# A change to a kernel

A Trainium2 kernel in Tile. Each change is traced through the code before it is run; then its result is given, and at the end why.

## The inputs

From the reference program:

~~~python
D_MODEL = 2048
BATCH = 1
SEQ = 512
DEPTH = 2
GRID_W = 64
CTX_LEN = 256
D_MIX = D_MODEL
MLA_V = 128
MLA_NOPE = 128
MLA_ROPE = 64
MLA_W = D_MIX // 2
MLA_HEADS = MLA_W // MLA_V
MLA_Q_RANK = 512
MLA_KV_RANK = 256
MLA_SCALE = (MLA_NOPE + MLA_ROPE) ** -0.5
MLA_QB = 128
LRU_W = D_MIX // 4
LRU_BLOCKS = 8
LRU_BW = LRU_W // LRU_BLOCKS
LRU_CONV = 4
LRU_C = 8.0
RET_HEADS = 4
RET_DH = 128
RET_W = RET_HEADS * RET_DH
RET_CHUNK = 128
RET_K_SCALE = RET_DH ** -0.5
ROPE_BASE = 10000.0
LN_EPS = 1e-5
RMS_EPS = 1e-6
ALPHA = (2 * DEPTH) ** 0.25
BETA = (8 * DEPTH) ** -0.25
SPLITS = (MLA_Q_RANK, MLA_KV_RANK, MLA_ROPE, MLA_W,
          LRU_W, LRU_W,
          RET_W, RET_W, RET_W, RET_W)
MIX_IN = sum(SPLITS)
kernel_name = 'hybrid_mla_rglru_retention_dit'
_drawn_inputs = setup_inputs
def setup_inputs(seed: int = 0) -> dict:
    key = jax.random.key(seed)
    ks = jax.random.split(key, 22)
    f32 = jnp.float32
    nrm = lambda k, shape, s: jax.random.normal(k, shape, f32) * s
    L = DEPTH
    u = jax.random.uniform(ks[17], (L, 2, LRU_W), f32, 0.9, 0.999)
    a0 = u ** (1.0 / LRU_C)
    lru_lambda = jnp.log(a0) - jnp.log1p(-a0)
    gamma0 = 1.0 - 2.0 ** (-5.0 - jnp.arange(RET_HEADS, dtype=f32))
    ret_decay = jnp.log(gamma0) - jnp.log1p(-gamma0) + nrm(ks[18], (L, 2, RET_HEADS), 0.05)
    return {
        'x': nrm(ks[0], (BATCH, SEQ, D_MODEL), 1.0),
        'c': nrm(ks[1], (BATCH, D_MODEL), 1.0),
        'ctx': nrm(ks[2], (BATCH, CTX_LEN, D_MODEL), 1.0),
        'c_ctx': nrm(ks[3], (D_MODEL,), 1.0),
        'w_ada': nrm(ks[4], (L, D_MODEL, 3 * D_MODEL), 0.5 * D_MODEL ** -0.5),
        'b_ada': nrm(ks[5], (L, 3 * D_MODEL), 0.02),
        'w_in': nrm(ks[6], (L, D_MODEL, MIX_IN), D_MODEL ** -0.5),
        'mla_q_norm_g': 1.0 + nrm(ks[7], (L, MLA_Q_RANK), 0.02),
        'mla_kv_norm_g': 1.0 + nrm(ks[8], (L, MLA_KV_RANK), 0.02),
        'mla_w_uq': nrm(ks[9], (L, MLA_Q_RANK, MLA_HEADS * (MLA_NOPE + MLA_ROPE)), MLA_Q_RANK ** -0.5),
        'mla_w_ukv': nrm(ks[10], (L, MLA_KV_RANK, MLA_HEADS * (MLA_NOPE + MLA_V)), MLA_KV_RANK ** -0.5),
        'lru_conv_w': nrm(ks[11], (L, LRU_CONV, LRU_W), LRU_CONV ** -0.5),
        'lru_conv_b': nrm(ks[12], (L, LRU_W), 0.02),
        'lru_w_r': nrm(ks[13], (L, 2, LRU_BLOCKS, LRU_BW, LRU_BW), LRU_BW ** -0.5),
        'lru_b_r': nrm(ks[14], (L, 2, LRU_W), 0.02),
        'lru_w_i': nrm(ks[15], (L, 2, LRU_BLOCKS, LRU_BW, LRU_BW), LRU_BW ** -0.5),
        'lru_b_i': nrm(ks[16], (L, 2, LRU_W), 0.02),
        'lru_lambda': lru_lambda,
        'ret_decay': ret_decay,
        'w_out': nrm(ks[19], (L, D_MIX, D_MODEL), BETA * D_MIX ** -0.5),
        'ln_g': 1.0 + nrm(ks[20], (L, D_MODEL), 0.02),
        'ln_b': nrm(ks[21], (L, D_MODEL), 0.02),
    }
def setup_inputs(seed=0):
    import zlib
    import numpy as np
    out = dict(_drawn_inputs(seed))
    spreads = {}
    factors = {'ctx': 3.165,
     'b_ada': 3.589,
     'mla_q_norm_g': 8.0,
     'mla_kv_norm_g': 8.0,
     'mla_w_uq': 8.0,
     'mla_w_ukv': 3.19,
     'lru_conv_b': 5.293,
     'lru_w_r': 3.268,
     'lru_b_r': 21.718,
     'lru_b_i': 8.0,
     'ret_decay': 21.992}
    for name, (base, spread) in spreads.items():
        noise = np.random.default_rng([zlib.crc32(name.encode()), seed]).standard_normal(out[name].shape)
        drawn = base * np.exp(spread * noise) if base else spread * noise
        out[name] = __import__('jax').numpy.asarray(drawn.astype(out[name].dtype))
    for name, factor in factors.items():
        out[name] = (out[name] * factor).astype(out[name].dtype)
    return out
~~~

## The kernel

This version passes the check below. Parts that the changes do not touch are left out, as marked.

~~~python
import math
from contextlib import ExitStack
import numpy as np
import concourse.bacc as bacc
import concourse.bass as bass
import concourse.tile as tile
from concourse import bass_utils, mybir
from concourse._compat import with_exitstack
F32 = mybir.dt.float32
F32R = mybir.dt.float32r
AF = mybir.ActivationFunctionType
OP = mybir.AluOpType
AX = mybir.AxisListType
P = 128
D = 2048
NK = D // P
DEPTH = 2
T_LAT = 512
T_CTX = 256
GRID_W = 64
ALPHA = (2 * DEPTH) ** 0.25
LN_EPS = 1e-5
RMS_EPS = 1e-6
MLA_SCALE = (128 + 64) ** -0.5
RET_SCALE = 128 ** -0.5
ROPE_BASE = 10000.0
TX = 1408
LATE = 8
EARLY = (5, 6)
SPLIT = 5
POOL = (1, 3, 4, 6, 7)
SLACK = [1.9, 0.3, -0.3, -0.5, 2.5]
RING = (16, 16, 16, 14, 12, 12, 8, 8)
KEEP = {"l": 10, "c": 4}
RANK = (2, 1, 0, 3)
ROOM = 1.8
NT = {"l": T_LAT, "c": T_CTX}
OFF = {"l": 0, "c": 512}
YORD = [8, 9, 10, 11, 12, 13, 14, 15, 0, 1, 2, 3, 4, 5, 6, 7]
PAR = {}
_n = 0
# ... lines 42 to 45 left out
NPAR = _n
RET_PERM = np.array([(m // 32) * 64 + b * 32 + m % 32
# ... lines 48 to 63 left out
def mcols(kind, j):
    c = COL0[kind]
    if kind in ("ret_q", "ret_k"):
        return c + j * P + RET_PERM
    return c + j * P + np.arange(P)
@with_exitstack
def hybrid_kernel(ctx: ExitStack, tc: tile.TileContext, a, out_l):
    nc = tc.nc
    ep = ctx.enter_context
    cst = ep(tc.tile_pool(name="cst", bufs=1))
    wst = ep(tc.tile_pool(name="wst", bufs=3))
    whl = ep(tc.tile_pool(name="whl", bufs=5))
    adp = ep(tc.tile_pool(name="adp", bufs=3))
    bigp = ep(tc.tile_pool(name="bigp", bufs=2))
    lp = ep(tc.tile_pool(name="lp", bufs=48))
    cp = ep(tc.tile_pool(name="cp", bufs=50))
    smp = ep(tc.tile_pool(name="smp", bufs=2))
    psA = ep(tc.tile_pool(name="psA", bufs=2, space=bass.MemoryType.PSUM))
    psB = ep(tc.tile_pool(name="psB", bufs=4, space=bass.MemoryType.PSUM))
    dr = ep(tc.tile_pool(name="dr", bufs=1, space=bass.MemoryType.DRAM))
    names = iter(range(10 ** 9))
    def nm(s):
        return f"{s}_{next(names)}"
    def LT(dt=F32):
        return lp.tile([P, 512], dt, name=nm("L"), tag="L")
    def CT(dt=F32):
        return cp.tile([P, 256], dt, name=nm("C"), tag="C")
    def ST(s, dt=F32):
        return LT(dt) if s == "l" else CT(dt)
    def BIG():
        return bigp.tile([P, 1552], F32, name=nm("big"), tag="big")
    def SM(w, tag, bufs=2):
        return smp.tile([P, w], F32, name=nm(tag), tag=tag, bufs=bufs)
# ... lines 97 to 100 left out
    def key(v):
        n = v.tensor.name
        return (n, v.offset) if n in halved else n
    def elems(v):
        return int(np.prod(v.shape[1:]))
    class Engine:
        def __init__(self, ns, fixed, per):
            self.ns, self.fixed, self.per, self.free, self.func = ns, fixed, per, 0.0, None
        def note(self, o, ins, func=None):
            ks = [key(v) for v in ins]
            t = max([clk[0], self.free, touch.get(key(o), 0.0)] + [ready.get(k, 0.0) for k in ks])
            t += self.fixed + self.per * max([elems(o)] + [elems(v) for v in ins])
            if func not in (None, AF.Copy, AF.Identity, AF.Square):
                func = AF.Exp if func == AF.Tanh else func
                t += 0.0 if func == self.func else 1.3
                self.func = func
            self.free = t
            ready[key(o)] = touch[key(o)] = t + 0.15
            for k in ks:
                touch[k] = max(touch.get(k, 0.0), t)
        def __getattr__(self, name):
            f = getattr(self.ns, name)
            def call(o, *a, **k):
                self.note(o, [v for v in (*a, *k.values()) if hasattr(v, "tensor")],
                          a[1] if name == "activation" else None)
                return f(o, *a, **k)
            return call
    V = Engine(nc.vector, 0.07, 0.00104)
    S = Engine(nc.scalar, 0.1, 0.00085)
    G = Engine(nc.gpsimd, 0.15, 0.0021)
    dma_free = [0.0]
    def fetch(o, i):
        nc.sync.dma_start(o, i)
        dma_free[0] = max(dma_free[0], clk[0]) + elems(o) * 512 / 360e3
        ready[key(o)] = dma_free[0] + 2.2
    act = S.activation
    tt = V.tensor_tensor
    ts = V.tensor_scalar
    stt = V.scalar_tensor_tensor
    def copyA(o, i):
        act(o, i, AF.Copy)
    def psum(pool, w, tag):
        t = pool.tile([P, w], F32, name=nm("p" + tag.lower()), tag=tag)
        touch[key(t)] = touch.get(ring[tag].pop(0), 0.0)
        ring[tag].append(key(t))
        return t
    def PA():
        return psum(psA, 1024, "A")
    def PB():
        return psum(psB, 512, "B")
    def pe_note(o, ins, dur):
        t = max([clk[0], 0.0 if key(o) in ready else touch.get(key(o), 0.0)]
                + [ready.get(key(v), 0.0) for v in ins])
        clk[0] = t + dur
        ready[key(o)] = clk[0] + 0.2
        for v in ins:
            touch[key(v)] = max(touch.get(key(v), 0.0), clk[0])
    def mm(o, w, r, **kw):
        n = r.shape[-1]
        full = r.dtype == F32
        pe_note(o, (w, r), max(n, 32) * (4 if full else 1) / 2400 / (4 if full and w.shape[-1] <= 32 else 1))
        nc.tensor.matmul(o, w, r, **kw)
    def transpose(o, i, k=P):
        pe_note(o, (i,), 0.11)
        nc.tensor.transpose(o, i, ident[0:k, 0:k])
    def pair(s):
        return ST(s, F32R), ST(s, F32R)
    def split(hi, lo, src):
        copyA(hi, src)
        tt(lo, src, hi.bitcast(F32), op=OP.subtract)
    def split_task(srcs):
        r = {s: pair(s) for s in srcs}
        for s in srcs:
            copyA(r[s][0], srcs[s])
        yield [r[s][0] for s in srcs]
        for s in srcs:
            tt(r[s][1], srcs[s], r[s][0].bitcast(F32), op=OP.subtract)
        return r
    class Weights:
        def __init__(self, srcs, packed):
            self.srcs, self.packed, self.n, self.st, self.hl = srcs, packed, 0, {}, {}
        def load(self, i):
            if i < len(self.srcs) and i not in self.st:
                st = wst.tile([P, 1024], F32, name=nm("ws"), tag="ws")
                fetch(st, self.srcs[i])
                self.st[i] = st
        def high(self, i):
            if i < 2 * len(self.srcs) and i not in self.hl:
                self.load(i // 2)
                hi = whl.tile([P, 512], F32R, name=nm("wh"), tag="wh")
                lo = whl.tile([P, 512], F32R, name=nm("wl"), tag="wl", bufs=4)
                o = (i % 2) * 512
                src = self.st[i // 2][:, o:o + 512]
                if i // 2 in self.packed:
                    src = src.rearrange("p (n k c) -> p n k c", n=2, c=64)
                    copyA(self.part(hi, 0), src[:, 0])
                else:
                    copyA(hi, src)
                self.hl[i] = [hi, lo, src]
        def low(self, i):
            if i in self.hl and self.hl[i][2] is not None:
                hi, lo, src = self.hl[i]
                if i // 2 in self.packed:
                    copyA(self.part(lo, 0), src[:, 1])
                    for n, t in enumerate((hi, lo)):
                        tt(self.part(t, 1), src[:, n], self.part(t, 0).bitcast(F32), op=OP.subtract)
                else:
                    tt(lo, src, hi.bitcast(F32), op=OP.subtract)
                self.hl[i][2] = None
        def part(self, t, n):
            return t.rearrange("p (k n c) -> p k n c", n=2, c=64)[:, :, n]
        def prepare(self, i):
            for k in range(5):
                self.high(i + k)
                if k < 4:
                    self.low(i + k)
        def get(self):
            i = self.n
            self.n += 1
            self.prepare(i)
            self.load((i + 5) // 2)
            self.load((i + 7) // 2)
            return self.hl.pop(i)[:2]
    bg, later, lanes = [], [], []
    done = set()
    banks = [4]
    def take(n):
        while banks[0] < n:
            yield 0.3
        banks[0] -= n
    def give(n):
        banks[0] += n
    def spawn(g, alone=False, behind=None):
        bg.append([g, clk[0], alone, behind])
    def defer(d, f):
        later.append((clk[0] + d, f))
    def when(d):
        if d is None:
            return clk[0]
        if isinstance(d, (int, float)):
            return clk[0] + d
        if isinstance(d, (list, tuple)):
            return max(when(v) for v in d)
        return ready.get(key(d), 0.0)
    def resume(lst, t):
        try:
            t[1] = when(next(t[0]))
        except StopIteration:
            lst.remove(t)
    agenda = []
    busy = [False]
    def step():
        while later and later[0][0] <= clk[0]:
            later.pop(0)[1]()
        if agenda:
            agenda[0].go(False)
            if agenda[0].done():
                agenda.pop()
        for t in list(bg[:1 if any(t[2] for t in bg[:2]) else 2]):
            for _ in range(4):
# ... lines 261 to 265 left out
    def flush():
        while later:
            later.pop(0)[1]()
    def drain():
        while bg:
            clk[0] += 0.5
            step()
    def mm3(pss, wa, wb, xs, first, last, pause=None):
        for ps, (xh, xl) in zip(pss, xs):
            mm(ps, wa, xh, start=first, stop=False)
            mm(ps, wa, xl, start=False, stop=False)
        if pause:
            pause()
        for ps, (xh, xl) in zip(pss, xs):
            mm(ps, wb, xh, start=False, stop=last)
    ident = cst.tile([P, P], F32, name="ident")
    fetch(ident, a["ident"])
    cvec = cst.tile([P, NK, 2], F32, name="cvec")
    fetch(cvec, a["cc"])
    par = cst.tile([P, DEPTH, NPAR], F32, name="par")
    fetch(par, a["par"])
    ones = cst.tile([P, P], F32, name="ones")
    V.memset(ones, 1.0 / P)
    one32 = cst.tile([P, 32], F32, name="one32")
    V.memset(one32, 1.0)
    cond = LT().rearrange("p (k c) -> p k c", c=32)
    V.memset(cond, 0.0)
    cond2 = cst.tile([P, NK, 2], F32, name="cond2")
    act(cond2, cvec, AF.Silu)
    V.tensor_copy(cond[:, :, 0:2], cond2)
    lns = cst.tile([P, 1], F32, name="lns")
    V.memset(lns, math.log(RET_SCALE))
    tiny = cst.tile([P, 1], F32, name="tiny")
    V.memset(tiny, 1e-35)
    ada = [cst.tile([P, 48, 2], F32, name=f"ada{l}") for l in range(DEPTH)]
    GB = [cst.tile([P, 2, 2, NK], F32, name=f"gb{l}") for l in range(DEPTH)]
    spt = cst.tile([P, 16 * DEPTH], F32, name="spt")
    def pv(l, k, i, n=1):
        o = PAR[k][0] + i
        return par[:, l, o:o + n]
    class Ada:
        def __init__(self, order):
            self.todo = [(cbs, n, q) for cbs in order for n in range(len(cbs)) for q in range(8)]
            self.w, self.n, self.nl = {}, 0, 0
        def load(self, i, slot):
            while self.nl < min(i, len(self.todo)):
                cbs, n, q = self.todo[self.nl]
                w = slot()
                fetch(w, a["wada"][cbs[n], :, q * 512:(q + 1) * 512])
                self.w[self.nl] = w
                self.nl += 1
        def steps(self, slot, ahead):
            cbs = self.todo[self.n][0]
            bank = PB()
            ps, pt = bank[:, 0:256], bank[:, 256:512]
            for n in range(len(cbs)):
                for q in range(0, 8, 2):
                    self.load(self.n + ahead, slot)
                    for g in range(4):
                        w = self.w[self.n + g // 2]
                        mm(ps[32 * g:32 * g + 32, n * 256:n * 256 + 256], cond[:, 2 * q + g, :],
                           w[:, (g % 2) * 256:(g % 2) * 256 + 256], start=(q == 0), stop=(q == 6),
                           tile_position=(0, 32 * g))
                    for _ in range(2):
                        self.w.pop(self.n)
                        self.n += 1
                    self.load(self.n + ahead, slot)
                    yield 0
            ev = LT()[:, 0:256]
            copyA(ev, ps)
            yield 3
            for k in range(2 * len(cbs)):
                transpose(pt[:, k * P:(k + 1) * P], ev[:, k * P:(k + 1) * P])
            yield 0
            for n, cb in enumerate(cbs):
                v = pt[:, n * 256:n * 256 + 256].rearrange("p (k g r) -> p k r g", k=2, g=4)[:, :, 0:2, :]
                o = ada[0][:, 2 * cb:2 * cb + 2, :]
                V.tensor_reduce(o, v, axis=AX.X, op=OP.add)
                tt(o, o, pv(0, "b_ada", 2 * cb, 2).unsqueeze(2).to_broadcast([P, 2, 2]), op=OP.add)
    def ada_rest(blocks):
        todo = [(i, k) for i in range(len(blocks)) for k in range(NK)]
        w = {}
        def load(n):
            if n < len(todo):
                i, k = todo[n]
                w[n] = adp.tile([P, 512], F32, name=nm("aw"), tag="aw")
                fetch(w[n], a["wadb"][i, k])
        for n in range(3):
            load(n)
        yield w[0]
        for i, (l, b) in enumerate(blocks):
            cs = 1 if l == DEPTH - 1 and b >= 8 else 2
            acc = [adp.tile([P, 512], F32, name=nm("acc"), tag=f"acc{c}", bufs=1) for c in range(cs)]
            for k in range(NK):
# ... lines 360 to 367 left out
                del w[n]
                load(n + 3)
                if n + 1 in w:
                    yield w[n + 1]
# ... lines 372 to 380 left out
            n = 64 * cs
            copyA(acc[0][0:n, 0:256], ps[0:n, 0:256])
            give(1)
            yield acc[0]
# ... lines 385 to 401 left out
    def g_block(j, n):
        ts(GB[0][:, :, 0, j:j + n], ada[0][:, 16 + j:16 + j + n, :].rearrange("p k i -> p i k"), 1.0, None, op0=OP.add)
    def b_block(j, n):
        V.tensor_copy(GB[0][:, :, 1, j:j + n], ada[0][:, j:j + n, :].rearrange("p k i -> p i k"))
    def gb_block(l, j, n):
        for i in range(2):
            G = GB[l][:, i, 0, j:j + n]
            B = GB[l][:, i, 1, j:j + n]
            sc = ada[l][:, 16 + j:16 + j + n, i]
            sh = ada[l][:, j:j + n, i]
            ts(G, sc, 1.0, None, op0=OP.add)
            tt(B, G, pv(l - 1, "ln_b", j, n), op=OP.mult)
            tt(B, B, sh, op=OP.add)
            tt(G, G, pv(l - 1, "ln_g", j, n), op=OP.mult)
    def gt_block(l, cs):
        ts(ada[l][:, 32:48, 0:cs], ada[l][:, 32:48, 0:cs], 1.0 / ALPHA, None, op0=OP.mult)
        done.add(("gt", l))
# ... lines 419 to 424 left out
        tt(e3, v, q3, op=OP.min)
# ... lines 426 to 429 left out
        tt(s, s, e, op=OP.mult)
        tt(r, s, s, op=OP.mult)
# ... lines 432 to 437 left out
        tt(acc, acc, s, op=OP.mult)
        ts(q, q, 0.0, None, op0=OP.max)
        tt(spt, q, acc, op=OP.add)
    def rsq(v, w):
        r, t = SM(w, "rsq_r"), SM(w, "rsq_t")
        act(t, v, AF.Sqrt)
        yield t
        V.reciprocal(r, t)
        tt(t, r, r, op=OP.mult)
        tt(t, t, v, op=OP.mult)
        ts(t, t, -0.5, 1.5, op0=OP.mult, op1=OP.add)
        tt(r, r, t, op=OP.mult)
        return r
    def fold(src, T):
        n = T // P
        ps = PB()
        for t in range(n):
            transpose(ps[:, t * P:(t + 1) * P], src[:, t * P:(t + 1) * P])
        o = SM(n, "fold")
        V.tensor_reduce(o, ps[:, :T].rearrange("p (t f) -> p t f", f=P), axis=AX.X, op=OP.add)
        return o
    def spread(col, n):
        ps = PB()
        for t in range(n):
            transpose(ps[:, t * P:(t + 1) * P], col[:, t:t + 1].to_broadcast([P, P]))
        return ps
    class Stat:
        def __init__(self, T, parts):
            self.T = T
            self.s, self.sd, self.qd, self.sq = (v[:, 0:T] for v in parts)
            self.r, self.m = self.s, self.sq
        def part(self, c):
            return Stat(c.stop - c.start, [v[:, c] for v in (self.s, self.sd, self.qd, self.sq)])
        def add(self, j, z):
            T = self.T
# ... lines 473 to 507 left out
        def norm(self, z, pool=True):
            tt(z, z, self.r, op=OP.mult)
            (G if pool else V).tensor_tensor(z, z, self.m, op=OP.subtract)
    def dram(name, n, w, dt=F32):
        return [dr.tile([P, w], dt, name=f"{name}{i}", tag=f"{name}{i}") for i in range(n)]
# ... lines 513 to 515 left out
    def store(o, i, d=2.0):
        defer(max(ready.get(key(i), 0.0) - clk[0], 0.0) + 0.2, lambda: nc.sync.dma_start(o, i))
    def spill_y(i, s, yh, yl):
        store(yd[s, "h"][i], yh.bitcast(F32))
        store(yd[s, "l"][i], yl.bitcast(F32))
    x = {}
    def xget(s, k):
        while (s, k) not in x:
            clk[0] += 0.5
            step()
        return x[s, k]
    def x_high(l, s, j, z):
        i = 0 if s == "l" else 1
        xm, (xh, xl) = ST(s), pair(s)
        ts(xm, z, GB[l][:, i, 0, j:j + 1], GB[l][:, i, 1, j:j + 1], op0=OP.mult, op1=OP.add)
        copyA(xh, xm)
        return xm, xh, xl
    def x_low(s, j, xm, xh, xl):
        tt(xl, xm, xh.bitcast(F32), op=OP.subtract)
        x[s, j] = (xh, xl)
    OUT = [[(m, "lc" if m >= LATE else "l") for m in range(NK)] + [(m, "c") for m in range(LATE)],
           [(m, "l") for m in (*range(NK), *range(NK - SPLIT, NK))]]
    wsrc, packed = [], set()
    for l in range(DEPTH):
        wsrc += [a["wing"][l, j] for j in range(8)]
        tiles = iter(range(len(mtiles(l))))
        for kind, _ in mtiles(l):
# ... lines 543 to 550 left out
    W = Weights(wsrc, packed)
    def project(xs, segs):
        ps = PA()
        o = {s: ps[:, OFF[s]:OFF[s] + NT[s]] for s in segs}
        for b in range(4):
            wh, wl = W.get()
            for kk in range(4):
                k = 4 * b + kk
                c = slice(kk * P, (kk + 1) * P)
                mm3([o[s] for s in segs], wh[:, c], wl[:, c], [xs(s, k) for s in segs], k == 0, k == NK - 1, step)
                step()
        return o
# ... lines 563 to 576 left out
    def unpack(pss, s):
        z, b = ST(s), ST(s)
        copyA(b[0:64], pss[s][64:128])
        for h in (slice(0, 64), slice(64, 128)):
            tt(z[h], pss[s][0:64], b[0:64], op=OP.add)
        return z
    SHUF = [(i + 16) % 32 for i in range(32)]
    def rope(raw, cs):
        yield raw
        sw, sh = LT(), LT()
        V.stream_shuffle(sh, raw, SHUF)
        G.tensor_tensor(sw, raw, cs[0], op=OP.mult)
        tt(sh, sh, cs[1], op=OP.mult)
        yield sw, sh
        tt(raw, sw, sh, op=OP.add)
        yield raw
    def rope_tables(k):
        t = [cst.tile([P, 512], F32, name=nm("cs"), tag=f"cs{i}") for i in range(2)]
        for i in range(2):
            fetch(t[i], a["rope"][k, i])
        return t
    def psplit(src, s):
        hl = pair(s)
        split(hl[0], hl[1], src)
        return hl
    PAD = {"l": 0, "c": 516}
    def lru_pad(pss, b, scale=None):
        G.memset(b[:, 0:2], 0.0)
        G.memset(b[:, 514:518], 0.0)
        G.memset(b[:, 774:776], 0.0)
        for s in "lc":
            o = b[:, PAD[s] + 2:PAD[s] + 2 + NT[s]]
            if scale:
                tt(o, pss[s], scale[s], op=OP.mult)
            else:
                copyA(o, pss[s])
    def lru(l, j, pad, gate, segs):
        st = LT()
# ... lines 615 to 630 left out
        HALF = [slice(0, 64), slice(64, 128)]
# ... lines 632 to 708 left out
    def silu_tiles(pss):
        r = {}
        for s, ps in pss.items():
            r[s] = ST(s)
            act(r[s], ps, AF.Silu)
        return r
    def raw_tiles(pss):
        r = {}
        for s, ps in pss.items():
            r[s] = ST(s)
            copyA(r[s], ps)
        return r
# ... lines 721 to 734 left out
    def ret_qk_evac(pss):
        r = {}
        for s, ps in pss.items():
            if s == "l":
                r[s] = LT()
                copyA(r[s], ps)
            else:
                r[s] = psplit(ps, s)
        return r
    def ret_rope(t, cs):
        yield from rope(t["l"], cs)
        t.update((yield from split_task({"l": t["l"]})))
        yield t["l"][1]
        t["ok"] = True
    def ret_vt(raw, v):
        for s, z in list(raw.items()):
            yield z
            yield from take(1)
            pt = PB()
            for t in range(NT[s] // P):
                transpose(pt[:, t * P:(t + 1) * P], z[:, t * P:(t + 1) * P])
            yield pt
            v.update((yield from split_task({s: pt[:, :NT[s]]})))
            give(1)
        yield v["l"][1], v["c"][1]
        v["ok"] = True
    tbusy = [False]
    def ret_head(l, h, q, k, v, gate, segs):
# ... lines 763 to 765 left out
        T = yield from ret_decay(l, h)
# ... lines 767 to 780 left out
            def pv_out(last):
                i, p, v = pend.pop(0)
                for a, b in ((0, 0), (0, 1), (1, 0)):
                    mm(po[:, :n], v[a], p[b], start=(i == 0 and a + b == 0), stop=(last and a == 1))
# ... lines 785 to 873 left out
    def kr_task(t, cs, kr):
        yield from rope(t["l"], cs)
        kr.update((yield from split_task({"l": t["l"]})))
        kr["c"] = t["c"]
    def small_proj(w, off, xs, segs, pause):
        ps = PA()
        n = len(xs)
        wh, wl = w
        for k in range(n):
            c = slice(off + k * P, off + (k + 1) * P)
            mm3([ps[:, OFF[s]:OFF[s] + NT[s]] for s in segs], wh[:, c], wl[:, c],
                [xs[k][s] for s in segs], k == 0, k == n - 1)
            pause()
        return {s: ps[:, OFF[s]:OFF[s] + NT[s]] for s in segs}
    KEYS = [("l", 0), ("l", 1), ("l", 2), ("l", 3), ("c", 0), ("c", 1)]
    class Attention:
        def __init__(self, l, qn, kvn, kr, cs, qsegs, yl):
            self.qn, self.kvn, self.kr, self.cs, self.qsegs = qn, kvn, kr, cs, qsegs
            self.prj = [{} for _ in range(4)]
            self.units = []
            for pr in range(4):
                for i in range(2):
                    for s in qsegs:
                        share = {}
                        self.units += [Unit(self, pr, i, s, hf, share, yl if pr == 3 else None)
                                       for hf in range(NT[s] // 256)]
            self.steps = [(pr, n) for pr in range(4) for n in range(8)]
            self.iS, self.iT, self.iV = (0, 0), (0, 0), 0
            self.a = 2
            self.posts, self.count = [], iter(range(10 ** 9))
        def after(self, t, g, urgent=False):
            self.posts.append((not urgent, t, next(self.count), g))
# ... lines 906 to 941 left out
        def split_out(self, o, n, pss):
            r = yield from split_task(pss)
            self.a += 1
            o[n] = r
        def split_values(self, o, k, ps):
            r = yield from split_task({"l": ps})
            give(1)
            o[k] = r["l"]
# ... lines 950 to 986 left out
        def scores(self):
            n, qi = self.iS
            self.a -= 1
            self.units[n].scores(qi)
            self.iS = (n, 1) if qi == 0 else (n + 1, 0)
        def turn(self):
            n, kp = self.iT
            banks[0] -= 1
            self.units[n].turn(kp)
            self.iT = (n, kp + 1) if kp + 1 < self.units[n].parts() else (n + 1, 0)
        def values(self):
            banks[0] -= 1
            self.units[self.iV].values()
            self.iV += 1
        def fill(self):
            self.project(*self.steps.pop(0))
        def go(self, wait):
            self.poll()
            o = self.options()
            if o:
                t = min((max(t, clk[0]), k, i) for i, (t, k, _) in enumerate(o))
                if t[0] <= clk[0]:
                    o[t[2]][2]()
                    return True
            if wait:
                ts_ = [v[0] for v in o] + [p[1] for p in self.posts]
                clk[0] = max(min(ts_) if ts_ else 0.0, clk[0] + 0.05)
            return False
        def done(self):
            return self.iV == len(self.units) and not self.posts
    class Unit:
        def __init__(self, at, pr, i, s, hf, share, keep):
            self.at, self.o, self.h, self.s, self.hf, self.i = at, at.prj[pr], 2 * pr + i, s, hf, i
            self.keys = KEYS if s == "l" else KEYS[4:]
            self.ksegs = "lc" if s == "l" else "c"
            self.off = {"l": 0, "c": 512 if s == "l" else 0}
            self.share, self.keep = share, keep
            self.normal, self.pt = [], {}
        def prepared(self):
            ks = [self.i, 3 + self.i, ("r", self.i)]
            if any(k not in self.o for k in ks):
                return None
            kn, q, qr = (self.o[k] for k in ks)
            return max(when([v for s in self.ksegs for v in kn[s]]), when(q[self.s]), when(qr[self.s]))
# ... lines 1031 to 1047 left out
        def softmax(self, ps, qi):
            nkey = len(self.keys) * P
            sc = ps[:, :nkey]
            sm = smp.tile([P, 4], F32, name=nm("soft"), tag="soft", bufs=4)
# ... lines 1052 to 1061 left out
        def turn(self, kp):
            pt = PB()
            for kk in range(2):
                for qi in range(2):
                    src = qi * 768 + (2 * kp + kk) * P
                    transpose(pt[:, kk * 256 + qi * P:kk * 256 + (qi + 1) * P], self.P[:, src:src + P])
            self.at.after(ready[key(pt)], self.turned(kp, pt))
        def turned(self, kp, pt):
            r = yield from split_task({"l": pt})
            give(1)
            self.pt[kp] = r["l"]
        def parts(self):
            return len(self.keys) // 2
        def complete(self):
            vs = [(ks, kt // 2) for ks, kt in self.keys[::2]]
            if len(self.pt) < self.parts() or any(v not in self.o for v in vs):
                return None
            return max(when(list(self.pt[kp])) for kp in self.pt) or 1e-9
# ... lines 1080 to 1110 left out
    def y_load(s, i, y):
        yh, yl = pair(s)
        fetch(yh.bitcast(F32), yd[s, "h"][i])
        fetch(yl.bitcast(F32), yd[s, "l"][i])
        y[i] = (yh, yl)
    def yget(y, i):
        while i not in y:
            clk[0] += 0.5
            step()
        return y[i]
    def out_proj(l, y, stats):
        zs = {s: [] for s in stats}
        held = []
        def xs(s, k):
            if k == 2 and held:
                stats[held[0][0]].add(0, held.pop(0)[1])
            return yget(y[s], YORD[k])
# ... lines 1128 to 1148 left out
        for m, segs in OUT[l]:
            if last and m == NK - SPLIT:
                return finish()
            z = {s: ST(s) for s in segs}
            for s in segs:
                fetch(z[s], res[s][m])
            ps = project(xs, segs)
            for s in segs:
                i = 0 if s == "l" else 1
                stt(z[s], ps[s], ada[l][:, 32 + m, i:i + 1], z[s], op0=OP.mult, op1=OP.add)
                zs[s].append((m, z[s]))
                if len(zs[s]) == 1:
                    held.append((s, z[s]))
                else:
                    stats[s].add(len(zs[s]) - 1, z[s])
                if len(zs[s]) == NK:
                    spawn(norm_task(l, s, [z for _, z in sorted(zs[s], key=lambda t: t[0])], stats[s]), s == "l")
    def norm_task(l, s, zs, stat, c=slice(0, T_LAT)):
        yield from stat.finish(LN_EPS / ALPHA ** 2)
# ... lines 1168 to 1171 left out
        for m in range(NK + 2):
# ... lines 1173 to 1175 left out
            if 0 < m <= NK:
                z = zs[m - 1]
                yield z
                if not last:
                    h[m - 1] = x_high(l + 1, s, m - 1, z)
                if last or s == "l":
                    o = z if last else ST(s)
                    act(o, z, AF.Identity, bias=pv(l, "ln_b", m - 1), scale=pv(l, "ln_g", m - 1))
                    store(out_l[m - 1][:, c] if last else res[s][m - 1], o, 0 if last else 2)
            if m > 1 and not last:
                yield h[m - 2][1]
                x_low(s, m - 2, *h.pop(m - 2))
                yield
    ep(tc.manual_schedule())
    AD = Ada([(b,) for b in (8, 9, 10, 11, 0, 12, 1, 13, 2, 14, 3, 15, 4, 5, 6, 7)])
    z0 = {"l": [], "c": []}
    def tokens(j2):
        for j in (2 * j2, 2 * j2 + 1):
            for s, src in (("l", a["xT"]), ("c", a["cT"])):
                z = ST(s)
                fetch(z, src[j])
                z0[s].append(z)
    tokens(0)
    AD.load(8, LT)
    W.load(0)
    tokens(1)
    AD.load(12, LT)
    tokens(2)
    tokens(3)
    AD.load(16, LT)
    W.load(1)
    shift = {}
    for s in "lc":
        shift[s] = ST(s)
        ps = PB()
        mm(ps[:, :NT[s]], ones, z0[s][0], start=True, stop=True)
        copyA(shift[s], ps[:, :NT[s]])
    sums = PB()
    squares = {s: [ST(s) for _ in range(2)] for s in "lc"}
    def center(j2):
        for j in (2 * j2, 2 * j2 + 1):
            for s in "lc":
                z = z0[s][j]
                tt(z, z, shift[s], op=OP.subtract)
                act(squares[s][j % 2], z, AF.Square)
    def add_up(j2):
        for j in (2 * j2, 2 * j2 + 1):
            for i, s in enumerate("lc"):
                for n, v in enumerate((z0[s][j], squares[s][j % 2])):
                    g = 64 * i + 32 * n
                    mm(sums[g:g + 32, :NT[s]], one32, v, start=j == 0, stop=j == NK - 1, tile_position=(0, g),
                       skip_group_check=True)
    rstd, rmean = {}, {}
    def statistics():
        sd = LT()
        V.memset(sd[64:128, 256:512], 0.0)
        copyA(sd[0:64], sums[0:64])
        copyA(sd[64:128, 0:256], sums[64:128, 0:256])
        yield
        ps = PB()
        for t in range(4):
            transpose(ps[:, t * P:(t + 1) * P], sd[:, t * P:(t + 1) * P])
        tot = SM(16, "tot", 1).rearrange("p (t q) -> p t q", q=4)
        V.tensor_reduce(tot, ps.rearrange("p (t q r) -> p t q r", q=4, r=32), axis=AX.X, op=OP.add)
        mu, v, t = SM(6, "st_mu6", 1), SM(6, "st_v6", 1), SM(6, "st_t6", 1)
        for i, c in enumerate((slice(0, 4), slice(4, 6))):
            n = c.stop - c.start
            ts(mu[:, c], tot[:, 0:n, 2 * i], 1.0 / (D * 32), None, op0=OP.mult)
            ts(v[:, c], tot[:, 0:n, 2 * i + 1], 1.0 / (D * 32), LN_EPS, op0=OP.mult, op1=OP.add)
        tt(t, mu, mu, op=OP.mult)
        tt(v, v, t, op=OP.subtract)
        yield
        r = yield from rsq(v, 6)
        tt(mu, mu, r, op=OP.mult)
        yield
        for dst, col in ((rstd, r), (rmean, mu)):
            dst["l"] = LT()
            bc = spread(col[:, 0:4], 4)
            yield
            copyA(dst["l"], bc)
            yield
        bc = PB()
        for t in range(4):
            transpose(bc[:, t * P:(t + 1) * P], (r, mu)[t // 2][:, 4 + t % 2:5 + t % 2].to_broadcast([P, P]))
        yield
        for n, dst in enumerate((rstd, rmean)):
            dst["c"] = CT()
            copyA(dst["c"], bc[:, 256 * n:256 * n + 256])
        yield
    def group_psum():
        pl_, pc_ = [PA(), PA()], [PB(), PB()]
        return [{"l": pl_[j // 2][:, (j % 2) * 512:(j % 2) * 512 + 512],
                 "c": pc_[j // 2][:, (j % 2) * 256:(j % 2) * 256 + 256]} for j in range(4)]
    xt = {}
    def scaled(j2):
        g_block(2 * j2, 2)
        ks = [(s, k) for k in (2 * j2, 2 * j2 + 1) for s in "lc"]
        for s, k in ks:
            xt[s, k] = pair(s)
            act(xt[s, k][0], z0[s][k], AF.Identity, scale=GB[0][:, "lc".index(s), 0, k:k + 1])
        for s, k in ks:
            stt(xt[s, k][1], z0[s][k], GB[0][:, "lc".index(s), 0, k:k + 1], xt[s, k][0].bitcast(F32),
                op0=OP.mult, op1=OP.subtract)
    def whole(j2):
        b_block(2 * j2, 2)
        ks = [(s, k) for k in (2 * j2, 2 * j2 + 1) for s in "lc"]
        for s, k in ks:
            z = z0[s][k]
            tt(z, z, rstd[s], op=OP.mult)
            G.tensor_tensor(z, z, rmean[s], op=OP.subtract)
        h = [x_high(0, s, k, z0[s][k]) for s, k in ks]
        for (s, k), v in zip(ks, h):
            x_low(s, k, *v)
            if k < KEEP[s]:
                store(res[s][k], z0[s][k], 0)
    def group(xps, j2, segs, xs=xget, pause=lambda: None):
        for k in (2 * j2, 2 * j2 + 1):
            wh, wl = W.get()
            for j in range(4):
                c = slice(j * P, (j + 1) * P)
                v = {s: xs(s, k) for s in segs}
                for s in segs:
                    st_ = k == 0 and (s == "l" or j % 2 == 0)
                    mm(xps[j][s], wh[:, c], v[s][0], start=st_, stop=False, skip_group_check=True)
                    mm(xps[j][s], wh[:, c], v[s][1], start=False, stop=False, skip_group_check=True)
                for s in segs:
                    mm(xps[j][s], wl[:, c], v[s][0], start=False, stop=k == NK - 1, skip_group_check=True)
                pause()
                step()
    def chain(*gs):
        for g in gs:
            yield from g
    def calls(*fs):
        for f in fs:
            f()
            yield
    W.prepare(0)
    center(0)
    for _ in AD.steps(LT, 16):
        pass
    scaled(0)
    add_up(0)
    for j2 in range(4, 8):
        tokens(j2)
        AD.load(16 + j2 - 3, LT)
    center(1)
    xps = group_psum()
    for i in range(8):
        st = [AD.steps(LT, RING[i]) for _ in range(1 if i == 7 else 2)]
        if i == 0:
            work = chain(calls(lambda: add_up(1), lambda: center(2)), st[0], calls(lambda: scaled(1)),
                         calls(lambda: add_up(2), lambda: center(3)), st[1], calls(lambda: add_up(3)))
        elif i == 1:
            work = chain(calls(lambda: center(4), lambda: add_up(4), lambda: center(5)), st[0],
                         calls(lambda: add_up(5), lambda: center(6), lambda: add_up(6), lambda: center(7)), st[1],
                         calls(lambda: add_up(7)), statistics())
        else:
            work = chain(*st)
        if 0 < i < 7:
            scaled(i + 1)
        for j in {7: (5, 6)}.get(i, (i - 2,) if i > 1 else ()):
            whole(j)
        group(xps, i, "lc", lambda s, k: xt[s, k], lambda: next(work, None))
        for _ in work:
            pass
    def fix_pads(pads):
        cols = LT()
        cv = cols.rearrange("p (k c) -> p k c", c=32)
        V.memset(cols, 0.0)
        for n in range(2):
            V.tensor_copy(cv[:, :, 2 * n:2 * n + 2], GB[0][:, :, n, :].rearrange("p i k -> p k i"))
        w = {}
        def load(k):
            w[k] = LT()
            fetch(w[k], a["wing"][0, k // 2, :, k % 2 * 512:k % 2 * 512 + 512])
        for k in range(4):
            load(k)
        yield cols
        yield from take(1)
        ps = PB()
        for q in range(4):
            yield [w[4 * q + g] for g in range(4)]
            for g in range(4):
                k = 4 * q + g
                mm(ps[32 * g:32 * g + 32, :], cv[:, k, :], w.pop(k), start=q == 0, stop=q == 3, tile_position=(0, 32 * g))
            if q < 3:
                for g in range(4):
                    load(4 * q + 4 + g)
        yield ps
        ev = LT()
        copyA(ev, ps)
        yield ev
        pt = PB()
        for j in range(4):
            transpose(pt[:, j * P:(j + 1) * P], ev[:, j * P:(j + 1) * P])
        give(1)
        yield pt
        o = SM(16, "fix", 1).rearrange("p (j r) -> p j r", j=4)
        V.tensor_reduce(o, pt.rearrange("p (j g r) -> p j r g", j=4, g=4)[:, :, 0:4, :], axis=AX.X, op=OP.add)
        ts(o[:, :, 0:2], o[:, :, 0:2], -1.0, None, op0=OP.mult)
        yield o
        for j in range(4):
            for i, s in enumerate("lc"):
                z = pads[j][:, PAD[s] + 2:PAD[s] + 2 + NT[s]]
                stt(z, rmean[s], o[:, j, i:i + 1], z, op0=OP.mult, op1=OP.add)
                act(z, z, AF.Identity, bias=o[:, j, 2 + i:3 + i])
            yield pads[j]
    whole(7)
    pads0 = []
    for j in range(4):
        if j % 2 == 0:
            b = BIG()
        pads0.append(b[:, 776 * (j % 2):776 * (j % 2) + 776])
        lru_pad(xps[j], pads0[j], rstd)
    for k in range(NK):
        for s in "lc":
            if k >= KEEP[s]:
                store(res[s][k], z0[s][k], 0)
    spawn(fix_pads(pads0), True)
    spawn(softplus_neg(), True)
    lanes.append([ada_rest([(0, 8 + b) for b in range(4)] + [(1, b) for b in range(12)]), 0.0])
    for l in range(DEPTH):
        last = l == DEPTH - 1
        qsegs = "l" if last else "lc"
        def proj(segs):
            return project(xget, segs)
# ... lines 1402 to 1405 left out
        for j in range(4):
            gates.append({})
            if l == 0:
                spawn(lru(l, j, pads[j], gates[j], qsegs), True)
# ... lines 1410 to 1412 left out
        else:
            pa = [PA(), PA()]
            gps = [{"l": pa[j // 2][:, (j % 2) * 512:(j % 2) * 512 + 512]} for j in range(4)]
            for j2 in range(8):
                group(gps, j2, "l")
            for j in range(4):
                gates[j].update(silu_tiles(gps[j]))
            for j in range(4):
                if j % 2 == 0:
                    b = BIG()
                pads.append(b[:, 776 * (j % 2):776 * (j % 2) + 776])
                lru_pad(proj("lc"), pads[-1])
                spawn(lru(l, j, pads[j], gates[j], qsegs), True)
        def mla_gates(js):
            for j in js:
                g = silu_tiles(proj(qsegs))
                for s in qsegs:
                    store(gd[s][j], g[s])
# ... lines 1431 to 1438 left out
            spawn(ret_vt(raw_tiles(proj("lc")), v))
# ... lines 1440 to 1442 left out
        kv = [raw_tiles(proj("lc")) for _ in range(2)]
# ... lines 1444 to 1456 left out
        def reload():
            for i in YORD[:3]:
                y_load("l", i, y["l"])
                yield 1
        at = Attention(l, qn, kvn, kr, cs2, qsegs, y["l"])
# ... lines 1462 to 1475 left out
        def rest():
            while agenda:
                yield 0.3
            flush()
            if not last:
                for i in YORD:
                    y_load("c", i, y["c"])
                    yield 1
# ... lines 1484 to 1494 left out
def rope_table(dim):
    rows = T_LAT // GRID_W
    quarter = dim // 4
    inv = (np.float32(ROPE_BASE) ** (-np.arange(quarter, dtype=np.float32) / np.float32(quarter))).astype(np.float32)
    row = np.repeat(np.arange(rows, dtype=np.float32), GRID_W)
    col = np.tile(np.arange(GRID_W, dtype=np.float32), rows)
    ang = np.stack([row[:, None] * inv, col[:, None] * inv], axis=1)
    c, s = np.cos(ang), np.sin(ang)
    full_c = np.concatenate([c, c], axis=2).reshape(T_LAT, 2, 2, quarter)
    full_s = np.concatenate([-s, s], axis=2).reshape(T_LAT, 2, 2, quarter)
    return [np.ascontiguousarray(v.reshape(T_LAT, dim).T.astype(np.float32)) for v in (full_c, full_s)]
def host_arrays(x, c, ctx, c_ctx, w_ada, b_ada, w_in, mla_q_norm_g, mla_kv_norm_g, mla_w_uq, mla_w_ukv,
                lru_conv_w, lru_conv_b, lru_w_r, lru_b_r, lru_w_i, lru_b_i, lru_lambda, ret_decay,
                w_out, ln_g, ln_b):
    L = DEPTH
    cont = np.ascontiguousarray
    def vec(v):
        v = np.asarray(v)
        return v.reshape(L, -1, P).transpose(2, 0, 1)
    A = {}
# ... lines 1515 to 1555 left out
def build(arrays):
    nc = bacc.Bacc("TRN2", target_bir_lowering=False, num_devices=1)
    a = {k: nc.dram_tensor(k, v.shape, mybir.dt.from_np(v.dtype), kind="ExternalInput").ap() for k, v in arrays.items()}
    o = nc.dram_tensor("out", (NK, P, T_LAT), F32, kind="ExternalOutput").ap()
    with tile.TileContext(nc) as tc:
        hybrid_kernel(tc, a, o)
    nc.finalize()
    return nc
def kernel(**inputs):
    arrays = host_arrays(**inputs)
    nc = build(arrays)
    res = bass_utils.run_bass_kernel_spmd(nc, [arrays], core_ids=[0])
    o = np.asarray(res.results[0]["out"])
    return np.ascontiguousarray(o.reshape(D, T_LAT).T)[None]
~~~

## The check

Each version is built for the chip and then run in the instruction-level simulator with its race detector on. The run must end, and the outputs must be finite and agree with the reference within bounds. A version can fail by a data race, a semaphore race, a deadlock, NaN or inf, wrong values, a read of memory that it has not written, or a refusal by the build. The simulator fills memory that was never written with NaN and refuses most reads of bytes that still belong to an earlier tile. Tile gives a tile its slot at its first write; tiles of one tag take their slots in the order in which the code first writes them, while other ready work may be reordered; a deadlock over slots is found when the kernel is built.

## Change 1, to the kernel above

~~~diff
--- before.py
+++ after.py
@@ -32,6 +32,7 @@
 SLACK = [1.9, 0.3, -0.3, -0.5, 2.5]
 RING = (16, 16, 16, 14, 12, 12, 8, 8)
 KEEP = {"l": 10, "c": 4}
+WHOLE = {3: (0,), 4: (1,), 5: (2, 3), 6: (4,), 7: (5, 6)}
 RANK = (2, 1, 0, 3)
 ROOM = 1.8
 NT = {"l": T_LAT, "c": T_CTX}
@@ -307,8 +308,10 @@
         def __init__(self, order):
             self.todo = [(cbs, n, q) for cbs in order for n in range(len(cbs)) for q in range(8)]
             self.w, self.n, self.nl = {}, 0, 0
+            self.before, self.then = {}, {}
         def load(self, i, slot):
             while self.nl < min(i, len(self.todo)):
+                self.before.pop(self.nl, int)()
                 cbs, n, q = self.todo[self.nl]
                 w = slot()
                 fetch(w, a["wada"][cbs[n], :, q * 512:(q + 1) * 512])
@@ -320,6 +323,7 @@
             ps, pt = bank[:, 0:256], bank[:, 256:512]
             for n in range(len(cbs)):
                 for q in range(0, 8, 2):
+                    self.then.pop(self.n, int)()
                     self.load(self.n + ahead, slot)
                     for g in range(4):
                         w = self.w[self.n + g // 2]
@@ -1195,13 +1199,13 @@
                 z = ST(s)
                 fetch(z, src[j])
                 z0[s].append(z)
+    for j in range(1, 8):
+        AD.before[4 * j + 4] = lambda j=j: tokens(j)
+        AD.then[4 * j + 4] = lambda j=j: (center(j), add_up(j - 1))
+    AD.then[36] = lambda: add_up(7)
     tokens(0)
     AD.load(8, LT)
     W.load(0)
-    tokens(1)
-    AD.load(12, LT)
-    tokens(2)
-    tokens(3)
     AD.load(16, LT)
     W.load(1)
     shift = {}
@@ -1309,31 +1313,25 @@
         for f in fs:
             f()
             yield
-    W.prepare(0)
     center(0)
+    for n in range(2):
+        W.high(n)
+        W.low(n)
     for _ in AD.steps(LT, 16):
         pass
     scaled(0)
-    add_up(0)
-    for j2 in range(4, 8):
-        tokens(j2)
-        AD.load(16 + j2 - 3, LT)
-    center(1)
     xps = group_psum()
     for i in range(8):
         st = [AD.steps(LT, RING[i]) for _ in range(1 if i == 7 else 2)]
         if i == 0:
-            work = chain(calls(lambda: add_up(1), lambda: center(2)), st[0], calls(lambda: scaled(1)),
-                         calls(lambda: add_up(2), lambda: center(3)), st[1], calls(lambda: add_up(3)))
-        elif i == 1:
-            work = chain(calls(lambda: center(4), lambda: add_up(4), lambda: center(5)), st[0],
-                         calls(lambda: add_up(5), lambda: center(6), lambda: add_up(6), lambda: center(7)), st[1],
-                         calls(lambda: add_up(7)), statistics())
+            work = chain(st[0], calls(lambda: scaled(1)), st[1])
+        elif i == 2:
+            work = chain(statistics(), *st)
         else:
             work = chain(*st)
         if 0 < i < 7:
             scaled(i + 1)
-        for j in {7: (5, 6)}.get(i, (i - 2,) if i > 1 else ()):
+        for j in WHOLE.get(i, ()):
             whole(j)
         group(xps, i, "lc", lambda s, k: xt[s, k], lambda: next(work, None))
         for _ in work:
~~~

### Trace

1. The diff, hunk by hunk.
 - A table `WHOLE` gives the group iterations at which `whole(j)` runs.
 - `Ada` gains `before` (hooks in `load`, keyed by `nl`) and `then` (hooks in `steps`, keyed by `n`).
 - `tokens(j)` for j=1..7 moves into `before[4*j+4]`. `center(j), add_up(j-1)` moves into `then[4*j+4]`, and `add_up(7)` into `then[36]`. These touch `z0`, `squares`, the L and C tags and the PSUM bank `sums`.
 - `W.prepare(0)` becomes high/low of halves 0 and 1. The old `add_up`, `center` and `tokens` calls are removed, and `statistics()` moves from i=1 to the front of i=2.

2. Do the hooks fire? `todo` has 16 × 8 = 128 entries. `load` advances `nl` one at a time, so keys 8, 12, ..., 32 are each met. In `steps`, `self.n` is 0, 2, 4, 6, then 8, 10, and so on, so the even keys 8..36 are met as well. The default `int` is called and returns 0. The lambdas bind `j=j`. `center` and `add_up` are defined later in the function, but the first `then` hook fires at n=8, inside group 0, after both definitions. Names and calls are sound.

3. Are the tokens loaded before `center` reads them? `AD.load(8)` fires no hook. `AD.load(16)` fires key 8 (`tokens(1)`) and key 12 (`tokens(2)`). The first `steps` with `ahead` 16 reaches nl=24 and fires keys 16 and 20 (`tokens(3)`, `tokens(4)`). At n=10, `load(26)` fires `tokens(5)`; at n=14, `load(30)` fires `tokens(6)`; at n=18, `load(34)` fires `tokens(7)`. `center(7)` runs at n=32. Every `z0[s][j]` is appended, in order, before its use.

4. Is `scaled` fed by centred data and finished columns? `scaled(1)` runs after `st[0]` of i=0, where n=8 ran `center(1)`; block 9 is done there. `scaled(2)` at i=1 needs `center(2)` (n=12) and block 10, both done in i=0. The middle trip `scaled(4)` at i=3 needs block 12, done in i=2, and `center(4)` from n=20. `scaled(7)` at i=6 needs block 15, done in i=5. All are satisfied.

5. Is `whole` fed? `statistics()` fills `rstd` and `rmean` in i=2, and `for _ in work` exhausts it there. `whole(0)` comes at i=3. `whole(3)` at i=5 needs block 3 of i=4; `whole(4)` at i=6 needs block 4 of i=5; `whole(5)` and `whole(6)` at i=7 need blocks 5 and 6 of i=6. `statistics` at i=2 follows `add_up(7)`, which fires at n=36 within i=1 (n runs 24..39). These orders hold.

6. The buffer `squares` is the next question: `squares = {s: [ST(s) for _ in range(2)] for s in "lc"}`, two tiles per stream. `center(j2)` writes both of them, at index `j % 2`, for j=2·j2 and 2·j2+1. `add_up(j2)` reads the same two, `squares[s][j % 2]`. One pair therefore fits, and `add_up(j2)` has to come between `center(j2)` and `center(j2+1)`. The old code kept that order throughout: `add_up(0)` then `center(1)`; `add_up(1), center(2)`; and at i=1 `center(4), add_up(4), center(5)`.

7. The new order by hand. Before the groups, `center(0)` writes the squares of z0[0] and z0[1]. At n=8 the tuple `(center(j), add_up(j - 1))` is evaluated left to right with j=1. `center(1)` overwrites both tiles with the squares of z0[2] and z0[3]; `add_up(0)` then adds z0[0], z0[1] and the squares of z0[2], z0[3]. Nothing between n=0 and n=8 reads the first squares. The middle trip at n=20 runs `center(4)`, then `add_up(3)` with the squares of z0[8], z0[9]. The last trips: n=32 runs `center(7)` and `add_up(6)` with the squares of z0[14], z0[15], and at n=36 `add_up(7)` adds those squares again.

8. Could this show up as a race instead? The activation that overwrites and the matmul that reads touch the same named tile, so Tile orders them in the order written: write, overwrite, read. The reads are well ordered and the bytes are written. Only the content is wrong.

9. Size of the error. The linear sums are right, since they read `z0[s][j]`. The square sum lacks channels 0–255 and counts channels 1792–2047 twice. For normal inputs the difference of two sums of 256 squares has a spread of about sqrt(4·256) = 32 variances, against 2048: about 1.6% of a token's variance, and about 0.8% of `rstd`, differing from token to token. The centring shift, a mean over 128 channels, is small and mostly drops out. The variance stays near 1, so `AF.Sqrt` gets a positive value and no NaN follows. `rstd` scales every `x` tile, the group evacuation in `lru_pad` and the residual spilled to `res`. The following layer norms need not cancel it, because the adaLN shift, the gates and the softmax do not scale linearly, and the drawn factors (8.0 on the query norm and on `mla_w_uq`) sharpen the attention. The kernel splits its operands into high and low parts to hold near fp32 precision, which an error near 1% far exceeds.

10. `sums` and the other banks. `add_up(0)` starts its four 32-row strips at j=0, and `stop` comes at j=15; the strips start at 0, 32, 64, 96, different quadrants, and the Trainium skill's PSUM page states that groups in different quadrants of one bank are independent. Tag B has `sums`, two of `group_psum` and one for `AD.steps`: four of four. `statistics` at i=2 runs before the lazily started `st`, so the B count does not grow.

11. L slots at i=5, where `whole(2)` and `whole(3)` run with no `step()` between: 12 z tiles, `cond`, 12 ada weights, 8 `xt`, 2 of `rstd`/`rmean` and 8 `x` make 43. `whole(2)` brings 47, and the four `xm`/`xh` of `whole(3)` ask for up to 51 of 48. The same count on the passing code at i=7 gives 41, then 45, then 49, so asking for more than 48 there is met by later releases. At i=5 the ada matmuls on TensorE use weights already loaded, and each `steps` trip frees two slots without needing the blocked copies. No cycle is seen.

12. The `W` change: `high(0)`, `low(0)`, `high(1)`, `low(1)` use source 0, loaded by `W.load(0)`. `get` calls `prepare(i)`, which fills halves up to 4 in the same index order, so nothing is read unwritten.

13. Weighing: the overwrite of `squares` in step 7 is certain on every schedule and gives finite, wrong variances; the slot pressure of step 11 is only possible. The forecast is that the run ends with finite values that fail the comparison with the reference.

Verdict before the run: it gives wrong values (chance of passing: 4 in 100).

### Result

The version deadlocked.

~~~text
DeadlockException: Deadlock detected!
Tile L_334_1570 (needed by I-1571, InstDMACopy from kernel.py::134) is waiting for a slot of tag 'L' of pool 'lp' (bufs=48); all of that tag's slots are held by L_0_97, L_112_584, L_114_588, L_179_937, L_181_956, L_215_1083, L_216_1084, L_221_1093, L_222_1094, L_22_267, L_24_271, L_253_1249, L_254_1250, L_258_1269, L_259_1270, L_264_1279, L_265_1280, L_287_1410, L_288_1412, L_289_1418, L_290_1420, L_292_1429, L_293_1430, L_296_1435, L_297_1436, L_301_1455, L_302_1456, L_307_1465, L_308_1466, L_313_1488, L_314_1489, L_319_1498, L_320_1499, L_327_1526, L_328_1528, L_329_1540, L_330_1542, L_331_1 [cut]
If the tiles on a line above must be live at the same time, raise bufs= for their tag or give some of them another tag.
  line 1564, in kernel: nc = build(arrays)
  line 1558, in build: with tile.TileContext(nc) as tc:
~~~

## Trying a fix

`L_334` is ada weight 107, fetched in group 5 at k=10, j=3. Step 11 counts 51 live L tiles after `whole(2)` and `whole(3)`. The first ada block frees 8, `RING[5]` = 12 fetches weights 100 to 107, and k=10 frees 2: 49 of 48. `L_22` and `L_24`, z0 tiles 4 and 5, await stores that `step()` issues later, behind this fetch on the sync queue. Likewise `L_253` and `L_254` await k=11 matmuls queued behind transposes of the next `ev`, an L tile behind `L_334`. The doubled `WHOLE` entry at 5 set this off. The repair must bound that block's fetches. A shorter ring keeps the new schedule and, for group 5, does not depend on when that group's stores are issued. Separately, the squares overwrite of step 7 needs `add_up(j - 1)` before `center(j)`.

~~~diff
--- before.py
+++ after.py
@@ -31,5 +31,5 @@
 POOL = (1, 3, 4, 6, 7)
 SLACK = [1.9, 0.3, -0.3, -0.5, 2.5]
-RING = (16, 16, 16, 14, 12, 12, 8, 8)
+RING = (16, 16, 16, 14, 12, 8, 8, 8)
 KEEP = {"l": 10, "c": 4}
 WHOLE = {3: (0,), 4: (1,), 5: (2, 3), 6: (4,), 7: (5, 6)}
@@ -1202,5 +1202,5 @@
     for j in range(1, 8):
         AD.before[4 * j + 4] = lambda j=j: tokens(j)
-        AD.then[4 * j + 4] = lambda j=j: (center(j), add_up(j - 1))
+        AD.then[4 * j + 4] = lambda j=j: (add_up(j - 1), center(j))
     AD.then[36] = lambda: add_up(7)
     tokens(0)
~~~

With 8 ahead, the first block of group 5 fetches 4 weights: 51 - 8 + 4 - 2 = 45, and `ev` makes 46, even with no store issued. Group 6 starts with 8 weights, reaches 47 after `whole(4)`, then trades two freed for two fetched. Group 7 counts as in the passing kernel. The swapped hook reads each pair of squares before its overwrite. The main risk is another slot cycle further on, where left-out lines and the shifted clock matter. Chance of passing: 80 in 100.

The patched version passed the check.

The run confirms that the two edits together pass the check; the patched version was not run on a chip. Neither edit was tested alone, and no run showed the squares fault. The shorter ring cures the slot deadlock and the swapped hook restores the needed order. The patch gives up four weights of prefetch in group 5. The text before the run says that the repair "must bound that block's fetches"; that is too strict, since spreading the releases is another way to lower the count. Moving `whole(2)` back to group 4 is a candidate for that, but it was not run.

## Why change 1 failed

The deciding rule comes from the check's text: tiles of one tag are first written in code order, so no later `L` tile can pass a fetch that waits for its slot. Before the change `whole(2)` ran at i=4, and its two z0 tiles were free by group 5, where the full ring then fitted.

For `squares` the rule is that ordered accesses protect the bytes, not their meaning: a pair must be read, in the order written, before the next `center` reuses it. The old call order, `add_up` before the next `center`, protected it.

On a chip. The build stops while the instructions are being ordered, so no program exists and nothing reaches a chip.

The trace in hindsight. Step 11 stood at the right place and closed it wrongly. "each `steps` trip frees two slots" leaves out the next `self.load(self.n + ahead, slot)`, which refills both, so the ring stays at 12. "without needing the blocked copies" holds only for the four trips of the first ada block: after them `ev` needs an `L` slot behind those copies, and its transposes come before the next ada matmuls.

The comparison with the passing code at i=7 does not carry over. There n starts at 120 and `todo` has 128 entries, so `min(i, len(self.todo))` stops the refill and the ring really drains. The comparable point was i=5 of the old order, which has two fewer z0 tiles. Step 13 therefore weighed wrongly: it called the slot pressure only possible and forecast a run that ends, where the build stops.

The overwrite of `squares` in step 7 is a real second fault by the code, but the build stopped before it could show, so step 9's size is unconfirmed. Its "The variance stays near 1" does not hold for the context: `ctx` is drawn with the factor 3.165, so its variance is near 10, which is still positive. The patched version mends it together with the ring.

To carry over. When work that releases tiles is moved later beside a prefetch ring of the same tag, count the held tiles at each refill. A ring that reloads what it consumes frees nothing, and a comparison with a point where the ring is draining does not hold.
